# A change to a kernel

A Trainium2 kernel in raw Bass. Each change is traced through the code before it is run; then its result is given, and at the end why.

## The inputs

From the reference program:

~~~python
D_MODEL = 1024
BATCH = 1
SEQ = 256
DEPTH = 1
N_META = 16
D_MIX = D_MODEL
D_HYENA = D_MIX // 2
D_HGRN = D_MIX - D_HYENA
HYENA_ORDER = 2
SHORT_CONV = 3
FILTER_EMB = 33
FILTER_BANDS = (FILTER_EMB - 1) // 2
FILTER_HIDDEN = 64
DECAY_TARGET = 1e-2
FAST_DECAY_PCT = 0.3
SLOW_DECAY_PCT = 1.5
HGRN_HEAD_DIM = 128
HGRN_HEADS = D_HGRN // HGRN_HEAD_DIM
CHUNK = 64
N_GROUPS = 8
EXPERTS_PER_GROUP = 8
N_EXPERTS = N_GROUPS * EXPERTS_PER_GROUP
TOP_K = 2
D_EXPERT = D_MODEL // 2
MOE_BLOCK = 128
D_HYENA_PROJ = (HYENA_ORDER + 1) * D_HYENA
D_HGRN_PROJ = 5 * D_HGRN
D_IN_PROJ = D_HYENA_PROJ + D_HGRN_PROJ
EPS = 1e-6
DEPTH_2 = 2
N_MEM = 256
N_BRANCH = 5
BRANCH_WIDTH = D_MODEL // 2
N_HEADS = 4
HEAD_DIM = BRANCH_WIDTH // N_HEADS
SB_BLOCK = 128
GMLP_BLOCK = 128
GM_GROUPS = 4
CONV_WIDTH = 4
ROPE_BASE = 10000.0
_first_inputs = second_inputs
_narrow_inputs = second_inputs
_drawn_inputs = setup_inputs
def setup_inputs(seed=0):
    out = dict(first_inputs(seed))
    for name, value in second_inputs(seed + 1).items():
        if name != "x":
            out[name + "_2"] = value
    return out
def setup_inputs(seed=0):
    import zlib
    import numpy as np
    out = dict(_drawn_inputs(seed))
    spreads = {}
    factors = {'lb_bwd': 4.615,
     'b_fgate_2': 26.088,
     'hgrn_norm': 3.975,
     'filt_freq': 3.375,
     'hyena_norm': 2.772,
     'norm_ffn': 3.011}
    for name, (base, spread) in spreads.items():
        noise = np.random.default_rng([zlib.crc32(name.encode()), seed]).standard_normal(out[name].shape)
        drawn = base * np.exp(spread * noise) if base else spread * noise
        out[name] = jnp.asarray(drawn.astype(out[name].dtype))
    for name, factor in factors.items():
        out[name] = (out[name] * factor).astype(out[name].dtype)
    return out
~~~

## The kernel

This version passes the check below. Parts that the changes do not touch are left out, as marked.

~~~python
import math
from contextlib import ExitStack
import numpy as np
import concourse.bass as bass
from concourse import mybir
F32 = mybir.dt.float32
I32 = mybir.dt.int32
ALU = mybir.AluOpType
ACT = mybir.ActivationFunctionType
AX = mybir.AxisListType.X
P = 128
D = 1024
KD = D // P
SEQ = 256
META = 16
T = META + SEQ
HALF = D // 2
HY = 3 * HALF // P
HG = 5 * HALF // P
CH = 64
PADT = (-META) % CH
TP = T + PADT
NCH = TP // CH
NF = T
TW = [P, P, T - 2 * P]
NE, NG, EPG = 64, 8, 8
CAP = 32
GRP = 4
NGRP = NE // GRP
FE = HALF
LAYERS = 2
NH, HD = 4, 128
NC2 = SEQ // CH
NBR = 5
EPS = 1e-6
MAGIC = 12582912.0
TWO_PI_HI = 6.28125
TWO_PI_LO = 2 * math.pi - 6.28125
BIG = 1e30
SCALE = HD ** -0.5
WSLOT = 4096
RING = 6
RING1 = 4
SHARED_W = 28300
class Pack:
    def __init__(self):
        self.parts, self.at, self.n = [], {}, 0
    def add(self, name, a):
        a = np.asarray(a, np.float32)
        full = np.zeros((P, a.shape[1]), np.float32)
        full[: a.shape[0]] = a
        self.at[name] = (self.n, a.shape[1])
        self.parts.append(full)
        self.n += a.shape[1]
    def array(self):
        return np.ascontiguousarray(np.concatenate(self.parts, axis=1))
def tiles_of(a):
    out = np.zeros((3 * P, a.shape[1]), np.float32)
    out[: a.shape[0]] = a
    return out.reshape(3, P, -1).transpose(1, 0, 2).reshape(P, -1)
# ... lines 61 to 97 left out
def filter_constants():
    c = Pack()
    th = np.pi * (2 * np.arange(NF) + 1) / (2 * T)
    ang = np.arange(T)[:, None] * th[None, :]
    c.add("cos", tiles_of(np.cos(ang)))
    c.add("sin", tiles_of(np.sin(ang)))
    c.add("icos", tiles_of(np.cos(ang).T / T))
    c.add("isin", tiles_of(np.sin(ang).T / T))
    return c
def filter_features():
    c = Pack()
    f = np.float32
    pos = np.arange(T, dtype=f)
    t = (pos / f(T - 1)).astype(f)
    bands = np.linspace(1e-4, 15, 16, dtype=f)
    ang = (f(2.0 * math.pi / T) * pos[:, None] * bands[None, :]).astype(f)
    z = np.concatenate([t[:, None], np.cos(ang), -np.sin(ang)], axis=-1)
    c.add("features", z.T)
    deltas = np.abs(np.linspace(math.log(1e-2) / 1.5, math.log(1e-2) / 0.3, HALF, dtype=f))
    c.add("window", tiles_of(np.exp(-t[:, None] * deltas[None, :])))
    return c
def cols(v):
    v = np.asarray(v)
    return v.reshape(-1, P).T
# ... lines 122 to 136 left out
def layer_params(a, l):
    c = Pack()
    c.add("norm_pre", cols(a["norm_pre_2"][l]))
    c.add("norm_post", cols(a["norm_post_2"][l]))
    c.add("mem_norm", cols(a["mem_norm_2"][l]))
    c.add("conv_q", cols(a["conv_q_2"][l]))
    c.add("conv_k", cols(a["conv_k_2"][l]))
    c.add("b_i", np.asarray(a["b_igate_2"][l])[:, None])
    c.add("b_f", np.asarray(a["b_fgate_2"][l])[:, None])
    return c
class Chain:
    def __init__(self, eng, sem):
        self.eng, self.sem, self.base, self.n = eng, sem, 0, 0
    def tick(self, ins):
        self.n += 1
        ins.then_inc(self.sem, 1)
    def link(self, ins):
        self.tick(ins)
        self.eng.wait_ge(self.sem, self.base + self.n)
    def turn(self, i, per, start):
        self.base, self.n = start + i * per, 0
    def end_turn(self, per):
        assert self.n == per, (self.sem, self.n)
class Layout:
    def __init__(self, arena, at=0):
        self.arena, self.at = arena, at
    def take(self, *dims):
        n = int(np.prod(dims))
        v = self.arena[:, self.at:self.at + n]
        self.at += n
        if len(dims) == 2:
            v = v.rearrange("p (a b) -> p a b", b=dims[1])
        elif len(dims) == 3:
            v = v.rearrange("p (a b c) -> p a b c", b=dims[1], c=dims[2])
        return v
def norm_squares(act, src, squares, done):
    act.activation(squares, src, ACT.Square).then_inc(done, 1)
def norm_sum(pe, ones, squares, n, out, done):
    for k in range(n):
        last = pe.matmul(out, ones, squares[:, k, :], start=(k == 0), stop=(k == n - 1))
    last.then_inc(done, 1)
def norm_rstd(act, chain, out, total, width, eps, done):
    chain.link(act.activation(out, total, ACT.Ln, bias=eps, scale=1.0 / width))
    act.activation(out, out, ACT.Exp, scale=-0.5).then_inc(done, 1)
def build_program(nc, d, spot, stop_after=None):
    with ExitStack() as ctx:
        named = {}
        def sem(name):
            if name not in named:
                named[name] = nc.alloc_semaphore(name)
            return named[name]
        ring = ctx.enter_context(nc.sbuf_tensor("ring", [P, RING, WSLOT], F32))
        arena = ctx.enter_context(nc.sbuf_tensor("arena", [P, SHARED_W], F32))
        rounds = ctx.enter_context(nc.sbuf_tensor("rounds", [P, 2], I32))
        pos_i = ctx.enter_context(nc.sbuf_tensor("pos_i", [P, SEQ], I32))
        ps = ctx.enter_context(nc.psum_tensor("ps", [P, 8, 512], F32))
# ... lines 193 to 201 left out
        def C(name, rows=P):
            at, w = spot["shape"][name]
            return const[0:rows, at:at + w]
        def P1(name, i=None, rows=P):
            at, w = spot["first"][name]
            return param1[0:rows, at:at + w] if i is None else param1[0:rows, at + i:at + i + 1]
# ... lines 208 to 221 left out
        def xr(v):
            return v.rearrange("p a b -> p (a b)")
# ... lines 224 to 233 left out
        UNITS = [("mem_k", "strip"), ("mem_v", "nat"), ("xa_q", "strip"), ("xa_z", "strip"),
# ... lines 235 to 238 left out
        UNIT_AT = {n: i for i, (n, _) in enumerate(UNITS)}
        JOB_AT, at = {}, 0
        JOB_ENDS = []
# ... lines 242 to 245 left out
        PAIRS = KD * NBR
        MERGE_AT = at
# ... lines 248 to 250 left out
        OUT_AT = at
# ... lines 252 to 254 left out
        JOBS = at
        NU = len(JOB_ENDS)
# ... lines 257 to 323 left out
        JEXPS = at
        ACT_LINKS = 17
        DVE_LINKS = 281
        def P2(name, i=0, rows=P):
            at, w = spot["layer"][name]
            return param2[0:rows, at + i:at + i + 1]
        def halves(v, par):
            return v.rearrange("p (a r t) -> p a r t", r=2, t=CH)[:, :, par, :]
        def evacuated(eng, l, j):
            eng.wait_ge(sem(f"job_out{j % 2}"), l * (JOBS // 2) + j // 2 + 1)
        def unit_evacuated(eng, l, name):
            j = JOB_ENDS[UNIT_AT[name]]
            evacuated(eng, l, j - 2)
            evacuated(eng, l, j - 1)
        def layers_sync(sp):
            sp.dma_start(pos_i[:, :], d["positions"].partition_broadcast(P)).then_inc(sem("in_pos"), 16)
            with sp.Fori(0, LAYERS) as l:
                w2 = d["w_layers"]
                for u in range(NU):
# ... lines 343 to 346 left out
                    else:
                        sp.wait_ge(sem("job"), l * JOBS + JOB_ENDS[u - RING])
                    width = 3072 if len(UNITS) <= u < len(UNITS) + PAIRS // 2 else WSLOT
                    sp.dma_start(ring[:, s, 0:width], w2[bass.ds(l * NU + u, 1), :, 0:width].rearrange("a p n -> (a p) n")).then_inc(sem(f"w3_in{s}"), 16)
                    if u == RING - 1:
                        sp.wait_ge(sem("layer_open"), l + 1)
                        for dst, name in ((param2, "param2"), (xr(w_if), "w_if"), (xr(gm_ws), "gm_ws")):
                            sp.dma_start(dst, d[name][bass.ds(l, 1)].rearrange("a p n -> (a p) n")).then_inc(sem("in_layer"), 16)
                        sp.dma_start(xr(mem_t), d["mem"]).then_inc(sem("in_mem"), 16)
                        sp.dma_start(xr(gm_rows), d["gm_rows"][bass.ds(l, 1), :].rearrange("a n -> (a n)").partition_broadcast(P)).then_inc(sem("in_rows"), 16)
            sp.wait_ge(sem("x_out"), LAYERS * 1)
            sp.dma_start(d["out"].rearrange("(k p) t -> p k t", p=P), x_tok).then_inc(sem("out"), 16)
            sp.wait_ge(sem("out"), 16)
        def layers_pe(pe):
            pe.sem_inc(sem("slots_open"), 1)
            pe.sem_inc(sem("layer_open"), 1)
            with pe.Fori(0, LAYERS) as l:
                def w(name, per, k):
                    pe.wait_ge(sem(name), l * per + k)
                def unit_in(u):
                    w(f"w3_in{u % RING}", 16 * NU // RING, 16 * (u // RING + 1))
                def bank_free(j):
                    w(f"job_out{j % 2}", JOBS // 2, j // 2)
# ... lines 370 to 398 left out
                def xa_logits(hd):
                    if hd >= 2:
                        w("xa_e", 2 * NH, 2 * hd - 2)
                    for st in range(2):
                        last = pe.matmul(ps[:, 2 + hd % 2, st * SEQ:(st + 1) * SEQ], xa_q[:, hd, st * P:(st + 1) * P], mem_k[:, hd, :], start=True, stop=True)
                    last.then_inc(sem("xl_ps"), 1)
# ... lines 405 to 423 left out
                def sb_logits(hd):
                    w("sb_zc", NH, hd - 1) if hd >= 2 else None
                    for kt in range(2):
                        last = pe.matmul(ps[:, 2 + hd % 2, kt * SEQ:(kt + 1) * SEQ], b_k[:, hd, kt * P:(kt + 1) * P], b_q[:, hd, :], start=True, stop=True)
                    last.then_inc(sem("sz_ps"), 1)
# ... lines 429 to 463 left out
                for hd in range(NH):
# ... lines 465 to 499 left out
                    last.then_inc(sem("mo_ps"), 1)
                def head_norm(src, tag):
                    for i in range(2):
                        last = pe.matmul(ps[:, 2 + i, :], mean_of, xr(src[:, 2 * i:2 * i + 2, :]), start=True, stop=True)
                    last.then_inc(sem(f"{tag}_mean"), 1)
                    w(f"{tag}_sq", 1, 1)
                    for i in range(2):
                        last = pe.matmul(ps[:, 4 + i, :], mean_of, xr(hn_sq[:, 2 * i:2 * i + 2, :]), start=True, stop=True)
                    last.then_inc(sem(f"{tag}_var"), 1)
# ... lines 509 to 521 left out
                w("mlh_r", 1, 1)
                for i, src in enumerate((b_q, b_q, b_k, b_k)):
                    pe.matmul(ps[:, 2 + i, :], C("rot"), xr(src[:, 2 * (i % 2):2 * (i % 2) + 2, :]), start=True, stop=True).then_inc(sem("rr_ps"), 1)
                w("rt_rot", 4, 4)
                for hd in range(NH):
# ... lines 527 to 563 left out
                for p in range(PAIRS):
# ... lines 565 to 568 left out
                    if n == 3 and c == 0:
                        w("rt_y", 1, 1)
                    t = ring[:, u % RING, (p % 2) * 1536:(p % 2 + 1) * 1536].rearrange("p (k m) -> p k m", m=P)
                    j = MERGE_AT + 2 * p
                    bank_free(j)
# ... lines 574 to 581 left out
                for i in range(KD):
                    u = len(UNITS) + PAIRS // 2 + i // 4
                    if i % 4 == 0:
                        unit_in(u)
                    t = ring[:, u % RING, :].rearrange("p (s k m) -> p s k m", s=4, k=KD)
                    j = OUT_AT + i
                    bank_free(j)
# ... lines 589 to 591 left out
                w("post_sq", 1, 1)
                pe.sem_inc(sem("slots_open"), 1)
                norm_sum(pe, ones, post_sq, KD, ps[:, 2, 0:SEQ], sem("ss_post"))
                w("x_out", 1, 1)
                pe.sem_inc(sem("layer_open"), 1)
        def layers_act(act):
            act.wait_ge(sem("rope_arg"), 1)
            act.activation(xr(rope), xr(rope), ACT.Sin).then_inc(sem("rope"), 1)
            lc = Chain(act, sem("act_layer_chain"))
            per = ACT_LINKS
            with act.Fori(0, LAYERS) as l:
                lc.turn(l, per, 0)
                link = lc.link
                def w(name, per, k):
                    act.wait_ge(sem(name), l * per + k)
                def take(name, dst, scale=None):
                    kind = UNITS[UNIT_AT[name]][1]
                    for i in range(4 if kind == "strip" else 2):
                        j = JOB_AT[name] + i
                        w("job", JOBS, j + 1)
                        src = ps[:, j % 2, 0:SEQ] if kind == "strip" else ps[:, j % 2, :]
                        if name == "ml_v":
                            src = src.rearrange("p (h n) -> p h n", h=NH)
                        if scale:
                            ins = act.mul(dst(i), src, scale)
                        else:
                            ins = act.copy(dst(i), src)
                        ins.then_inc(sem(f"job_out{j % 2}"), 1)
                def exps(name):
                    for i in range(4):
                        j = JOB_AT[name] + i
                        w("job", JOBS, j + 1)
                        act.activation(esig[:, j % 2, :], ps[:, j % 2, 0:SEQ], ACT.Exp, scale=-1.0).then_inc(sem("jexp"), 1)
# ... lines 625 to 682 left out
                for hd in range(NH):
# ... lines 684 to 689 left out
                    for c in range(NC2):
                        par, tt = c % 2, c // 2
                        v = ml_d[CH * par:CH * (par + 1), tt, :]
                        act.activation(v, v, ACT.Exp, bias=ml_col[CH * par:CH * (par + 1), tt * 4 + hd:tt * 4 + hd + 1]).then_inc(sem("ml_de"), 1)
                def head_norm(src, tag):
                    w(f"{tag}_c", 1, 1)
                    act.activation(xr(hn_sq), xr(src), ACT.Square).then_inc(sem(f"{tag}_sq"), 1)
                    w(f"{tag}_var", 1, 1)
                    link(act.activation(xr(hn_r), ps[:, 4:6, :].rearrange("p a b -> p (a b)"), ACT.Ln, bias=eps))
                    act.activation(xr(hn_r), xr(hn_r), ACT.Exp, scale=-0.5).then_inc(sem(f"{tag}_r"), 1)
# ... lines 700 to 728 left out
        def layers_dve(dve):
# ... lines 730 to 747 left out
            start, per = vc.n, DVE_LINKS
            with dve.Fori(0, LAYERS) as l:
                vc.turn(l, per, start)
                def w(name, per, k):
                    dve.wait_ge(sem(name), l * per + k)
                def gates(name, dst, silu=True):
                    for i in range(4):
                        j = JOB_AT[name] + i
                        w("jexp", JEXPS, JEXP_AT[name] + i + 1)
                        e = esig[:, j % 2, :]
                        out = sem(f"job_out{j % 2}")
                        link(dve.tensor_scalar(e, e, 1.0, None, ALU.add))
                        if silu:
                            link(dve.reciprocal(e, e))
                            dve.tensor_tensor(dst[:, i, :], ps[:, j % 2, 0:SEQ], e, ALU.mult).then_inc(out, 1)
                        else:
                            dve.reciprocal(dst[:, i, :], e).then_inc(out, 1)
                w("mem_r", 1, 1)
                w("in_layer", 48, 48)
# ... lines 767 to 805 left out
                for i in range(8):
                    name, tap = ("ml_q", "conv_q") if i < 4 else ("ml_k", "conv_k")
                    evacuated(dve, l, JOB_AT[name] + i % 4)
                    dst = (ml_q if i < 4 else ml_k)[:, i % 4, :]
                    link(dve.tensor_scalar(dst, wide[:, i, 0:SEQ], P2(tap, i % 4), None, ALU.mult))
                    for t in range(1, 4):
                        ins = dve.scalar_tensor_tensor(dst, wide[:, i, t:t + SEQ], P2(tap, 4 * t + i % 4), dst, ALU.mult, ALU.add)
                        if i == 7 and t == 3:
                            ins.then_inc(sem("ml_conv"), 1)
                        else:
                            link(ins)
                gates("ml_o", ml_o, silu=False)
# ... lines 818 to 831 left out
                def by_chunk(v):
                    return v.rearrange("p (c t) -> p c t", t=CH)
                def over(v):
                    return v.unsqueeze(2).to_broadcast([4, NC2, CH])
# ... lines 836 to 857 left out
                for hd in range(NH):
# ... lines 859 to 885 left out
                    dve.tensor_tensor(halves(ml_q[:, hd, :], 1), ps[:, 3, 0:P].rearrange("p (a t) -> p a t", t=CH), halves(ml_qd, 1),
                                      ALU.mult).then_inc(sem("ml_h"), 1)
                def head_norm(src, tag):
                    w(f"{tag}_mean", 1, 1)
                    dve.tensor_tensor(xr(src), xr(src), ps[:, 2:4, :].rearrange("p a b -> p (a b)"), ALU.subtract).then_inc(sem(f"{tag}_c"), 1)
                    w(f"{tag}_c", 1, 1)
                    w(f"{tag}_r", 1, 1)
                    link(dve.tensor_tensor(xr(src), xr(src), xr(hn_r), ALU.mult))
                w("ml_h", NH, NH)
                head_norm(ml_q, "mlh")
# ... lines 896 to 917 left out
                gates("rt_z", y_all[:, 3])
                for i, src in enumerate((b_q, b_q, b_k, b_k)):
                    s = src[:, 2 * (i % 2):2 * (i % 2) + 2, :]
                    w("rr_ps", 4, i + 1)
                    t = rt_t[:, i % 2, :].rearrange("p (h t) -> p h t", h=2)
# ... lines 923 to 947 left out
                for p in range(PAIRS):
# ... lines 949 to 954 left out
                    w("job", JOBS, j + 2)
                    out = e if n else merged[:, c, :]
                    dve.tensor_tensor(out, ps[:, (j + 1) % 2, 0:SEQ], e, ALU.mult).then_inc(sem(f"job_out{(j + 1) % 2}"), 1)
                    evacuated(dve, l, j + 1)
                    if n:
                        dve.tensor_tensor(merged[:, c, :], merged[:, c, :], e, ALU.add).then_inc(sem("merged"), 1)
                    else:
                        dve.nop().then_inc(sem("merged"), 1)
                    w("merged", PAIRS, p + 1)
# ... lines 964 to 985 left out
        decay = m6.take(2, NCH)
        head_sq = m6.take(4, T)
        assert m6.at <= 2 * WSLOT
        e1 = Layout(arena, free_at)
        xn = e1.take(2, D)
        router = e1.take(KD, NG + NE)
        logits = e1.take(2, NG + NE)
        pick = e1.take(2, NE)
        slot_of = e1.take(2, NE)
        chosen = e1.take(2, NE)
        small = e1.take(24, 16)
        onehot = e1.take(2, P)
        weighted = e1.take(2, P)
        xg = e1.take(KD, P)
        back = e1.take(SEQ)
        gate_e = e1.take(FE)
        mid = e1.take(FE)
        mid_t = e1.take(FE // P, P)
        y_slot = e1.take(D)
        assert e1.at <= SHARED_W
        x_tok = h[:, :, META:T]
        an = a[:, :, 0:SEQ]
        def xr(v):
            return v.rearrange("p a b -> p (a b)")
        block_one = nc.Block()
        block = block_one.__enter__()
        def job_evacuated(eng, j):
            eng.wait_ge(sem(f"strip_out{j % 2}"), j // 2 + 1)
        def strip_at(j):
            return ps[:, j % 2, 0:T]
        @block.sync
        def _(sp):
            sp.dma_start(const, d["const"]).then_inc(sem("in_const"), 16)
            sp.dma_start(param1, d["param1"]).then_inc(sem("in_param1"), 16)
            sp.dma_start(feat[0:33, 0:T], d["features"][0:33, 0:T]).then_inc(sem("in_feat"), 16)
            sp.dma_start(fw1[0:33, :], d["filt_w1"]).then_inc(sem("in_feat"), 16)
            sp.dma_start(fw2[0:64, :], d["filt_w2"]).then_inc(sem("in_feat"), 16)
            sp.dma_start(xr(h), d["h"]).then_inc(sem("in_h"), 16)
            sp.dma_start(fw3[0:64, :, :], d["filt_w3"].rearrange("k (a b) -> k a b", b=HALF)).then_inc(sem("in_w3"), 16)
            sp.dma_start(xr(window), d["features"][:, T:T + 3 * HALF]).then_inc(sem("in_w3"), 16)
            sp.dma_start(four.rearrange("p a b c -> p (a b c)"), d["fourier"]).then_inc(sem("in_four"), 16)
            for u in range(10):
                if u >= RING1:
                    sp.wait_ge(sem("strip"), 4 * (u - RING1 + 1))
                sp.dma_start(ring[:, u % RING1, :], d["w_first"][u]).then_inc(sem(f"w1_in{u % RING1}"), 16)
            sp.wait_ge(sem("xn"), 16)
            sp.dma_start(xr(router), d["router"]).then_inc(sem("in_router"), 16)
            sp.wait_ge(sem("rounds"), 1)
            n_rounds = sp.value_load(rounds[0:1, 0:1], min_val=1, max_val=SEQ // CAP)
            with sp.Fori(0, n_rounds) as r:
                with sp.Fori(0, NGRP) as g:
                    for v in range(12):
                        s = (v + 2) % RING
                        sp.wait_ge(sem("unit_free"), (r * NGRP + g) * 12 + v + 1)
                        if v < 8:
                            src = d["w_gate" if v < 4 else "w_up"][bass.ds(g * GRP, GRP), (v % 4) * 2 * P:(v % 4 + 1) * 2 * P, :]
                            for k in range(2):
                                sp.dma_start(ring[:, s, k * 2048:(k + 1) * 2048].rearrange("p (e n) -> p e n", n=FE),
                                             src[:, k * P:(k + 1) * P, :].rearrange("e p n -> p e n")).then_inc(sem(f"w2_in{s}"), 16)
                        else:
                            src = d["w_down"][bass.ds(g * GRP, GRP), (v - 8) * P:(v - 7) * P, :]
                            for k in range(2):
                                sp.dma_start(ring[:, s, k * 2048:(k + 1) * 2048].rearrange("p (e n) -> p e n", n=D),
                                             src[2 * k:2 * k + 2].rearrange("e p n -> p e n")).then_inc(sem(f"w2_in{s}"), 16)
            if stop_after == "experts":
                sp.wait_ge(sem("x_final"), 8)
                sp.dma_start(d["out"].rearrange("(k p) t -> p k t", p=P), x_tok).then_inc(sem("out"), 16)
                sp.wait_ge(sem("out"), 16)
        @block.tensor
        def _(pe):
            def strip(j, unit, s, rhs, n):
                if j % 4 == 0:
                    pe.wait_ge(sem(f"w1_in{unit % RING1}"), 16 * (unit // RING1 + 1))
                if j >= 2:
                    job_evacuated(pe, j - 2)
                w = ring[:, unit % RING1, :].rearrange("p (s k m) -> p s k m", s=4, k=KD)
                for k in range(KD):
                    last = pe.matmul(ps[:, j % 2, 0:n], w[:, s, k, :], rhs(k), start=(k == 0), stop=(k == KD - 1))
                last.then_inc(sem("strip"), 1)
            pe.wait_ge(sem("in_feat"), 48)
            pe.matmul(ps[0:64, 2, 0:T], fw1[0:33, :], zT[0:33, :], start=True, stop=True).then_inc(sem("hid"), 1)
            pe.wait_ge(sem("sq_mix"), 1)
            pe.wait_ge(sem("in_const"), 16)
            norm_sum(pe, ones, a, KD, ps[:, 3, 0:T], sem("ss_mix"))
            pe.wait_ge(sem("hid_act"), 1)
            pe.matmul(ps[0:64, 2, 0:T], fw2[0:64, :], hid[0:64, :], start=True, stop=True).then_inc(sem("hid"), 1)
            pe.wait_ge(sem("hid_act"), 2)
            pe.wait_ge(sem("in_w3"), 32)
            n = 0
            for tt in range(3):
                for c in range(4):
                    if n >= 4:
                        pe.wait_ge(sem("filt"), n - 3)
                    pe.matmul(ps[0:TW[tt], 4 + n % 4, :], hid[0:64, tt * P:tt * P + TW[tt]], fw3[0:64, c, :],
                              start=True, stop=True).then_inc(sem("filt_ps"), 1)
                    n += 1
            pe.wait_ge(sem("in_four"), 16)
            pe.wait_ge(sem("filt_sd"), 4)
            n = 0
            for o in range(2):
                for part, basis in ((0, cosm), (1, sinm)):
                    for ft in range(3):
                        if n >= 4:
                            pe.wait_ge(sem("spectrum"), n - 3)
                        else:
                            pe.wait_ge(sem("filt"), 12)
                        for tt in range(3):
                            last = pe.matmul(ps[0:TW[ft], 4 + n % 4, :], basis[0:TW[tt], tt, ft * P:ft * P + TW[ft]],
                                             filt[0:TW[tt], tt, 2 * part + o, :], start=(tt == 0), stop=(tt == 2))
                        last.then_inc(sem("spectrum_ps"), 1)
                        n += 1
            pe.wait_ge(sem("normed_mix"), KD)
            for j in range(HY + HG):
                strip(j, j // 4, j % 4, lambda k: a[:, k, :], T)
            for o in range(2):
                pe.wait_ge(sem("z"), 4 * (o + 1))
                if o == 0:
                    pe.wait_ge(sem("spectrum"), 12)
                for tt in range(3):
                    if tt == 2:
                        pe.wait_ge(sem("zt"), 3 * o + 1)
                    for c in range(4):
                        last = pe.transpose(ps[0:TW[tt], 2 + tt % 2, c * P:(c + 1) * P], conv[:, c, tt * P:tt * P + TW[tt]], ident)
                    last.then_inc(sem("zt_ps"), 1)
                pe.wait_ge(sem("zt"), 3 * (o + 1))
                for ft in range(3):
                    n = 3 * o + ft
                    if n >= 2:
                        pe.wait_ge(sem("yf"), n - 1)
                    for part, basis in ((0, cosm), (1, sinm)):
                        for tt in range(3):
                            last = pe.matmul(ps[0:TW[ft], 4 + 2 * (n % 2) + part, :], basis[0:TW[tt], tt, ft * P:ft * P + TW[ft]],
                                             zt[0:TW[tt], tt, :], start=(tt == 0), stop=(tt == 2))
                    last.then_inc(sem("uf_ps"), 1)
                pe.wait_ge(sem("yf"), 3 * (o + 1))
                for c in range(4):
                    if c >= 2:
                        pe.wait_ge(sem("z"), 4 * (o + 1) + c - 1)
                    for ft in range(3):
                        for part, basis in ((0, icos), (1, isin)):
                            last = pe.matmul(ps[:, 2 + c % 2, 0:T], yf[0:TW[ft], ft, part, c * P:(c + 1) * P],
                                             basis[0:TW[ft], ft, :], start=(ft == 0 and part == 0), stop=(ft == 2 and part == 1))
                    last.then_inc(sem("conv_ps"), 1)
            for c in range(NCH):
                job_evacuated(pe, 26)
                job_evacuated(pe, 27)
                if c >= 2:
                    pe.wait_ge(sem("vt"), c - 1)
                elif c == 0:
                    pe.wait_ge(sem("z"), 12)
                for hd in range(NH):
                    last = pe.transpose(ps[0:CH, 4 + c % 2, hd * P:(hd + 1) * P], hg[:, 12 + hd, c * CH:(c + 1) * CH], ident)
                last.then_inc(sem("vt_ps"), 1)
            pe.wait_ge(sem("sq_hy"), 1)
            job_evacuated(pe, HY + HG - 2)
            norm_sum(pe, ones, padded4, 4, ps[:, 0, 0:T], sem("ss_hy"))
            for it in range(2 * NH):
                hd, bwd = it // 2, it % 2
                b = it % 2
                out = 5 + hd % 2
                pe.wait_ge(sem("scan_in"), it + 1)
                if it >= 1:
                    pe.wait_ge(sem("scores"), it)
                    pe.wait_ge(sem("keys_t"), it)
                if it == 0:
                    pe.wait_ge(sem("vt"), NCH)
                for c in range(NCH):
                    last = pe.matmul(ps[0:CH, 2, c * CH:(c + 1) * CH], f_kk[:, b, c * CH:(c + 1) * CH],
                                     f_q[:, b, c * CH:(c + 1) * CH], start=(c == 0), stop=(c == NCH - 1), skip_group_check=True)
                last.then_inc(sem("scores_ps"), 1)
                for i in range(NCH - 1):
                    c = i + bwd
                    last = pe.transpose(ps[0:CH, 3, i * P:(i + 1) * P], f_kd[:, b, c * CH:(c + 1) * CH], ident)
                last.then_inc(sem("keys_ps"), 1)
                pe.wait_ge(sem("keys_t"), it + 1)
                if it >= 1:
                    pe.wait_ge(sem("state"), it)
                for i in range(NCH - 1):
                    c = i + bwd
                    last = pe.matmul(ps[:, 4, i * P:(i + 1) * P], kd_t[0:CH, i, :], vt[0:CH, c, hd * P:(hd + 1) * P],
                                     start=(i == 0), stop=(i == NCH - 2), skip_group_check=True)
                last.then_inc(sem("state_ps"), 1)
                pe.wait_ge(sem("scores"), it + 1)
                pe.wait_ge(sem("state"), it + 1)
                if hd >= 2 and not bwd:
                    pe.wait_ge(sem("head"), hd - 1)
                for c in range(NCH):
                    last = pe.matmul(ps[:, out, c * CH:(c + 1) * CH], vt[0:CH, c, hd * P:(hd + 1) * P],
                                     sc_m[0:CH, b, c * CH:(c + 1) * CH], start=(c == 0 and not bwd), stop=False, skip_group_check=True)
                    if c != (NCH - 1 if bwd else 0):
                        i = c if bwd else c - 1
                        last = pe.matmul(ps[:, out, c * CH:(c + 1) * CH], states[:, b, i * P:(i + 1) * P],
                                         f_qe[:, b, c * CH:(c + 1) * CH], start=False, stop=False, skip_group_check=True)
                last.then_inc(sem("scan_ps"), 1)
            for hd in range(NH):
                if hd == 0:
                    pe.wait_ge(sem("sq_head"), 1)
                pe.matmul(ps[:, [2, 3, 4, 7][hd], 0:T], ones, head_sq[:, hd, :], start=True, stop=True).then_inc(sem("ss_head"), 1)
            pe.wait_ge(sem("mixed_hg"), NH)
            pe.wait_ge(sem("mixed_hy"), NH)
            pe.sem_inc(sem("unit_free"), 4)
            for j in range(HY + HG, HY + HG + KD):
                strip(j, j // 4, j % 4, lambda k: conv[:, k, META:T] if k < 4 else hg[:, k - 4, TP - SEQ:TP], SEQ)
            pe.wait_ge(sem("sq_ffn"), 1)
            pe.sem_inc(sem("unit_free"), 2)
            norm_sum(pe, ones, a[:, :, 0:SEQ], KD, ps[:, 2, 0:SEQ], sem("ss_ffn"))
            pe.wait_ge(sem("normed_ffn"), KD)
            n = 0
            for tt in range(2):
                for k in range(KD):
                    if n >= 4:
                        pe.wait_ge(sem("xn"), n - 3)
                    pe.transpose(ps[:, 3 + n % 4, 0:P], a[:, k, tt * P:(tt + 1) * P], ident).then_inc(sem("xn_ps"), 1)
                    n += 1
            pe.wait_ge(sem("in_router"), 16)
            for tt in range(2):
                for k in range(KD):
                    last = pe.matmul(ps[:, 7, tt * (NG + NE):(tt + 1) * (NG + NE)], a[:, k, tt * P:(tt + 1) * P], router[:, k, :],
                                     start=(k == 0), stop=(k == KD - 1))
            last.then_inc(sem("logits_ps"), 1)
            pe.wait_ge(sem("chosen"), 1)
            pe.matmul(ps[:, 7, 0:NE], C("before"), chosen[:, 0, :], start=True, stop=True)
            pe.matmul(ps[:, 7, NE:2 * NE], ones, chosen[:, 0, :], start=True, stop=False)
            pe.matmul(ps[:, 7, NE:2 * NE], C("before"), chosen[:, 1, :], start=False, stop=True)
            pe.matmul(ps[:, 7, 2 * NE:3 * NE], ones, chosen[:, 0, :], start=True, stop=False)
            pe.matmul(ps[:, 7, 2 * NE:3 * NE], ones, chosen[:, 1, :], start=False, stop=True).then_inc(sem("slots_ps"), 1)
            pe.wait_ge(sem("rounds"), 1)
            n_rounds = pe.value_load(rounds[0:1, 0:1], min_val=1, max_val=SEQ // CAP)
            with pe.Fori(0, n_rounds) as r:
                with pe.Fori(0, NGRP) as g:
                    it = pe.snap(r * NGRP + g)
                    pe.wait_ge(sem("onehot"), it + 1)
                    for k in range(KD):
                        for tt in range(2):
                            last = pe.matmul(ps[:, 4 + k // 4, (k % 4) * P:(k % 4 + 1) * P], xn[:, tt, k * P:(k + 1) * P],
                                             onehot[:, tt, :], start=(tt == 0), stop=(tt == 1))
                    last.then_inc(sem("gather_ps"), 1)
                    for tt in range(2):
                        last = pe.transpose(ps[:, 7, tt * P:(tt + 1) * P], weighted[:, tt, :], ident)
                    last.then_inc(sem("back_ps"), 1)
                    pe.wait_ge(sem("xg"), 2 * it + 2)
                    for v in range(8):
                        s = (v + 2) % RING
                        pe.wait_ge(sem(f"w2_in{s}"), it * 64 + (v // RING + 1) * 32)
                        w = ring[:, s, :].rearrange("p (k e n) -> p k e n", k=2, n=FE)
                        for k in range(2):
                            for e in range(GRP):
                                last = pe.matmul(ps[CAP * e:CAP * (e + 1), v // 4, :], xg[:, (v % 4) * 2 + k, CAP * e:CAP * (e + 1)],
                                                 w[:, k, e, :], start=(v % 4 == 0 and k == 0), stop=(v % 4 == 3 and k == 1))
                        last.then_inc(sem("unit_free"), 1)
                    pe.wait_ge(sem("mid"), it + 1)
                    for c in range(FE // P):
                        last = pe.transpose(ps[:, 6, c * P:(c + 1) * P], mid[:, c * P:(c + 1) * P], ident)
                    last.then_inc(sem("mid_ps"), 1)
                    pe.wait_ge(sem("mid_t"), it + 1)
                    for v in range(8, 12):
                        s = (v + 2) % RING
                        pe.wait_ge(sem(f"w2_in{s}"), it * 64 + (v // RING + 1) * 32)
                        w = ring[:, s, :].rearrange("p (e n) -> p e n", n=D)
                        for half in range(2):
                            for e in range(GRP):
                                last = pe.matmul(ps[CAP * e:CAP * (e + 1), 2 + half, :], mid_t[:, v - 8, CAP * e:CAP * (e + 1)],
                                                 w[:, e, half * 512:(half + 1) * 512], start=(v == 8), stop=(v == 11))
                        last.then_inc(sem("unit_free"), 1)
                    pe.wait_ge(sem("y_slot"), 2 * it + 2)
                    for k in range(KD):
# ... lines 1252 to 1257 left out
        def _(act):
# ... lines 1259 to 1272 left out
            act.activation(lb[:, :, 0, :], lb[:, :, 0, :], ACT.Exp).then_inc(sem("lb_exp"), 1)
            for j in range(HY + HG):
                act.wait_ge(sem("strip"), j + 1)
                if j < HY:
                    if j == 0:
                        act.wait_ge(sem("edges"), 1)
# ... lines 1279 to 1281 left out
                elif 24 <= j < 28:
                    act.wait_ge(sem("hg_zero"), 1)
                    act.copy(hg[:, j - HY, PADT:TP], strip_at(j)).then_inc(sem(f"strip_out{j % 2}"), 1)
                else:
                    act.activation(sig[:, j % 2, :], strip_at(j), ACT.Exp, scale=-1.0).then_inc(sem("strip_exp"), 1)
            for c in range(NCH):
# ... lines 1288 to 1293 left out
            for it in range(2 * NH):
# ... lines 1295 to 1301 left out
                act.activation(f_kd[:, b, :], f_kd[:, b, :], ACT.Exp).then_inc(sem("scan_exp"), 1)
                last_of = f_cum[:, b, 0:TP:CH] if it % 2 else f_cum[:, b, CH - 1:TP:CH]
                act.activation(decay[:, b, :], last_of, ACT.Exp).then_inc(sem("scan_exp"), 1)
                act.wait_ge(sem("keys_ps"), it + 1)
# ... lines 1306 to 1313 left out
            act.wait_ge(sem("strip_out0"), 20)
# ... lines 1315 to 1321 left out
            act.wait_ge(sem("rounds"), 1)
            n_rounds = act.value_load(rounds[0:1, 0:1], min_val=1, max_val=SEQ // CAP)
            with act.Fori(0, n_rounds) as r:
                with act.Fori(0, NGRP) as g:
                    it = act.snap(r * NGRP + g)
                    act.wait_ge(sem("back_ps"), it + 1)
                    act.copy(back, ps[:, 7, 0:SEQ]).then_inc(sem("back"), 1)
                    act.wait_ge(sem("unit_free"), it * 12 + 6 + 4)
                    act.activation(gate_e, ps[:, 0, :], ACT.Exp, scale=-1.0).then_inc(sem("gate_exp"), 1)
                    act.wait_ge(sem("mid_ps"), it + 1)
# ... lines 1332 to 1337 left out
        def _(dve):
# ... lines 1339 to 1366 left out
            for rows, tiles in ((P, slice(0, 2)), (TW[2], slice(2, 3))):
                fwd = filt[0:rows, tiles, 0:2, :].rearrange("p t o n -> p t (o n)")
                bwd = filt[0:rows, tiles, 2:4, :].rearrange("p t o n -> p t (o n)")
                dve.tensor_tensor(bwd, fwd, bwd, ALU.subtract).then_inc(sem("filt_sd"), 1)
                dve.wait_ge(sem("filt_sd"), 1 if rows == P else 3)
                dve.scalar_tensor_tensor(fwd, fwd, 2.0, bwd, ALU.mult, ALU.subtract).then_inc(sem("filt_sd"), 1)
            raw = P1("lb").rearrange("p (d r h) -> p d r h", d=2, r=2)
# ... lines 1374 to 1380 left out
            dve.memset(hg[:, 0:1, 0:1], 0.0).then_inc(sem("hg_zero"), 1)
            for j in range(HY + HG):
                if j < HY:
                    job_evacuated(dve, j)
                    src = padded[:, j % 4, :]
                    y = conv[:, j, :]
                    link(dve.tensor_scalar(y, src[:, 0:T], P1("conv_w", j), P1("conv_b", j), ALU.mult, ALU.add))
                    link(dve.scalar_tensor_tensor(y, src[:, 1:T + 1], P1("conv_w", HY + j), y, ALU.mult, ALU.add))
                    dve.scalar_tensor_tensor(y, src[:, 2:T + 2], P1("conv_w", 2 * HY + j), y, ALU.mult, ALU.add).then_inc(sem("convolved"), 1)
                    if j < 4:
                        dve.wait_ge(sem("convolved"), j + 1)
                        dve.nop().then_inc(sem("z"), 1)
                elif not 24 <= j < 28:
                    dve.wait_ge(sem("strip_exp"), j - HY + 1 - (4 if j >= 28 else 0))
                    e = sig[:, j % 2, :]
                    y = hg[:, j - HY, PADT:TP]
                    link(dve.tensor_scalar(e, e, 1.0, None, ALU.add))
                    out = sem(f"strip_out{j % 2}")
                    if 16 <= j < 24:
                        dve.reciprocal(y, e).then_inc(out, 1)
                    else:
                        link(dve.reciprocal(e, e))
                        dve.tensor_tensor(y, strip_at(j), e, ALU.mult).then_inc(out, 1)
# ... lines 1404 to 1436 left out
            for it in range(2 * NH):
# ... lines 1438 to 1443 left out
                dve.wait_ge(sem("log_f"), it + 1)
                order = slice(None, None, -1) if bwd else slice(None)
                cum, rel = f_cum[:, b, :], f_rel[:, b, :]
                link(dve.tensor_tensor_scan(cum[:, order], C("run"), f_lf[:, b, :][:, order], 0.0, ALU.mult, ALU.add))
                c3 = cum.rearrange("p (c t) -> p c t", t=CH)
                mid_at, end_at = (CH - 1 - CH // 2, 0) if bwd else (CH // 2, CH - 1)
                tick(dve.tensor_tensor(rel.rearrange("p (c t) -> p c t", t=CH), c3, c3[:, :, mid_at:mid_at + 1].to_broadcast([P, NCH, CH]), ALU.subtract))
                dve.tensor_tensor(f_kd[:, b, :].rearrange("p (c t) -> p c t", t=CH), c3[:, :, end_at:end_at + 1].to_broadcast([P, NCH, CH]), c3,
# ... lines 1452 to 1457 left out
                dve.wait_ge(sem("scores_ps"), it + 1)
                mask = C("anticausal" if bwd else "causal", CH).unsqueeze(1).to_broadcast([CH, NCH, CH])
                dve.tensor_tensor(sc_m[0:CH, b, :].rearrange("p (c t) -> p c t", t=CH), ps[0:CH, 2, 0:TP].rearrange("p (c t) -> p c t", t=CH),
                                  mask, ALU.mult).then_inc(sem("scores"), 1)
# ... lines 1462 to 1464 left out
                if bwd:
# ... lines 1466 to 1470 left out
                    dve.tensor_copy(hg[:, 4 + hd, PADT:TP], ps[:, 5 + hd % 2, PADT:TP]).then_inc(sem("head"), 1)
                else:
                    link(dve.tensor_copy(st[:, 0, :], u[:, 0, :]))
                    for i in (1, 2):
# ... lines 1475 to 1481 left out
            for c in range(KD):
                j = HY + HG + c
                dve.wait_ge(sem("strip"), j + 1)
                dve.tensor_tensor(h[:, c, META:T], h[:, c, META:T], ps[:, j % 2, 0:SEQ], ALU.add).then_inc(sem(f"strip_out{j % 2}"), 1)
            dve.wait_ge(sem("ss_ffn"), 1)
# ... lines 1487 to 1489 left out
            for n in range(2 * KD):
                dve.wait_ge(sem("xn_ps"), n + 1)
                dve.tensor_copy(xn[:, n // KD, (n % KD) * P:(n % KD + 1) * P], ps[:, 3 + n % 4, 0:P]).then_inc(sem("xn"), 1)
            def sm(i, n=8):
                return small[:, 2 * i:2 * i + 2, 0:n]
            def bc(v, n):
                return v.to_broadcast([P, 2, n])
            def first_max(values, best, hot, t1):
                link(dve.tensor_reduce(best, values, AX, ALU.max))
                link(dve.tensor_tensor(t1, values, bc(best, 8), ALU.is_ge))
                link(dve.tensor_scalar(t1, t1, -64.0, 64.0, ALU.mult, ALU.add))
                link(dve.tensor_tensor(t1, t1, eight, ALU.add))
                link(dve.tensor_reduce(hot[:, :, 0:1], t1, AX, ALU.min))
                link(dve.tensor_copy(first, hot[:, :, 0:1]))
                link(dve.tensor_tensor(hot, eight, bc(first, 8), ALU.is_equal))
# ... lines 1505 to 1531 left out
            def spread(out, per_expert):
                for tt in range(2):
                    ins = dve.tensor_tensor(out[:, tt, :].rearrange("p (g e) -> p g e", g=NG), g_hot[:, tt, :].unsqueeze(2).to_broadcast([P, NG, EPG]),
                                            per_expert[:, tt, :].unsqueeze(1).to_broadcast([P, NG, EPG]), ALU.mult)
                    link(ins)
# ... lines 1537 to 1546 left out
            dve.wait_ge(sem("rounds"), 1)
            n_rounds = dve.value_load(rounds[0:1, 0:1], min_val=1, max_val=SEQ // CAP)
            mc = Chain(dve, sem("expert_chain"))
            per = 4
            slots = C("slots").unsqueeze(1).to_broadcast([P, GRP, CAP])
            with dve.Fori(0, n_rounds) as r:
                with dve.Fori(0, NGRP) as g:
                    it = dve.snap(r * NGRP + g)
                    mc.turn(it, per, 0)
                    for tt in range(2):
                        mc.tick(dve.tensor_tensor(onehot[:, tt, :].rearrange("p (e s) -> p e s", e=GRP), slots,
                                                  slot_of[:, tt, bass.ds(g * GRP, GRP)].unsqueeze(2).to_broadcast([P, GRP, CAP]), ALU.is_equal))
                    dve.wait_ge(mc.sem, mc.base + mc.n)
                    for tt in range(2):
                        ins = dve.tensor_tensor(weighted[:, tt, :].rearrange("p (e s) -> p e s", e=GRP), onehot[:, tt, :].rearrange("p (e s) -> p e s", e=GRP),
                                                pick[:, tt, bass.ds(g * GRP, GRP)].unsqueeze(2).to_broadcast([P, GRP, CAP]), ALU.mult)
                    ins.then_inc(sem("onehot"), 1)
                    dve.wait_ge(sem("gather_ps"), it + 1)
# ... lines 1565 to 1570 left out
                    dve.wait_ge(sem("gated"), it + 1)
                    dve.wait_ge(sem("unit_free"), it * 12 + 6 + 8)
                    dve.tensor_tensor(mid, gate_e, ps[:, 1, :], ALU.mult).then_inc(sem("mid"), 1)
                    dve.wait_ge(sem("unit_free"), it * 12 + 6 + 12)
                    for half in range(2):
                        dve.tensor_copy(y_slot[:, half * 512:(half + 1) * 512], ps[:, 2 + half, :]).then_inc(sem("y_slot"), 1)
# ... lines 1577 to 1595 left out
        nc.all_engine_barrier()
        with nc.Block() as block:
            @block.sync
            def _(sp):
                layers_sync(sp)
            @block.tensor
            def _(pe):
                layers_pe(pe)
            @block.scalar
            def _(act):
                layers_act(act)
            @block.vector
            def _(dve):
                layers_dve(dve)
INPUTS = ["const", "fourier", "features", "param1", "filt_w1", "filt_w2", "filt_w3", "h", "w_first", "router",
          "w_gate", "w_up", "w_down", "positions", "mem", "w_layers", "param2", "w_if", "gm_ws", "gm_rows"]
def strips(w):
    w = np.asarray(w)
    n = w.shape[1] // P
    return w.reshape(KD, P, n, P).transpose(2, 1, 0, 3).reshape(n, P, KD * P)
def units(s):
    return s.reshape(-1, 4, P, KD * P).transpose(0, 2, 1, 3).reshape(-1, P, WSLOT)
def layout(a):
# ... lines 1619 to 1625 left out
    out["w_first"] = np.concatenate([units(strips(a["w_in"][0])), units(strips(a["w_out"][0]))])
    router = np.concatenate([a["w_router_group"][0], a["w_router_expert"][0].reshape(D, NE)], axis=1)
    out["router"] = router.reshape(KD, P, NG + NE).transpose(1, 0, 2).reshape(P, -1)
    for n in ("w_gate", "w_up", "w_down"):
        out[n] = a[n][0]
    out["positions"] = a["positions_2"].reshape(SEQ)
# ... lines 1632 to 1655 left out
def kernel(stop_after=None, **inputs):
    import concourse.bacc as bacc
    from concourse.bass_utils import run_bass_kernel_spmd
    arrays, spot = layout({k: np.asarray(v) for k, v in inputs.items()})
    nc = bacc.Bacc("TRN2", target_bir_lowering=False, num_devices=1)
    send, d = {}, {}
    for name in INPUTS:
        v = np.ascontiguousarray(arrays[name])
        send[f"in_{name}"] = v
        d[name] = nc.dram_tensor(f"in_{name}", v.shape, mybir.dt.from_np(v.dtype), kind="ExternalInput").ap()
    d["out"] = nc.dram_tensor("out", (D, SEQ), F32, kind="ExternalOutput").ap()
# ... lines 1667 to 1670 left out
~~~

## The check

Each version is built for the chip and then run in the instruction-level simulator with its race detector on. The run must end, and the outputs must be finite and agree with the reference within bounds. A version can fail by a data race, a semaphore race, a deadlock, NaN or inf, wrong values, a read of memory that it has not written, or a refusal by the build. The simulator fills memory that was never written with NaN and refuses most reads of bytes that still belong to an earlier tile.

## Change 1, to the kernel above

~~~diff
--- before.py
+++ after.py
@@ -1028,25 +1028,28 @@
                 if u >= RING1:
                     sp.wait_ge(sem("strip"), 4 * (u - RING1 + 1))
                 sp.dma_start(ring[:, u % RING1, :], d["w_first"][u]).then_inc(sem(f"w1_in{u % RING1}"), 16)
-            sp.wait_ge(sem("xn"), 16)
-            sp.dma_start(xr(router), d["router"]).then_inc(sem("in_router"), 16)
+            def expert_unit(v, g, free):
+                s = (v + 2) % RING
+                sp.wait_ge(sem("unit_free"), free + v + 1)
+                for k in range(2):
+                    if v < 8:
+                        src = d["w_gate" if v < 4 else "w_up"][bass.ds(g * GRP, GRP), ((v % 4) * 2 + k) * P:((v % 4) * 2 + k + 1) * P, :]
+                        dst = ring[:, s, k * 2048:(k + 1) * 2048].rearrange("p (e n) -> p e n", n=FE)
+                    else:
+                        src = d["w_down"][bass.ds(g * GRP + 2 * k, 2), (v - 8) * P:(v - 7) * P, :]
+                        dst = ring[:, s, k * 2048:(k + 1) * 2048].rearrange("p (e n) -> p e n", n=D)
+                    sp.dma_start(dst, src.rearrange("e p n -> p e n")).then_inc(sem(f"w2_in{s}"), 16)
+            for v in range(12):
+                if v == RING:
+                    sp.wait_ge(sem("xn"), 16)
+                    sp.dma_start(xr(router), d["router"]).then_inc(sem("in_router"), 16)
+                expert_unit(v, 0, 0)
             sp.wait_ge(sem("rounds"), 1)
             n_rounds = sp.value_load(rounds[0:1, 0:1], min_val=1, max_val=SEQ // CAP)
-            with sp.Fori(0, n_rounds) as r:
-                with sp.Fori(0, NGRP) as g:
-                    for v in range(12):
-                        s = (v + 2) % RING
-                        sp.wait_ge(sem("unit_free"), (r * NGRP + g) * 12 + v + 1)
-                        if v < 8:
-                            src = d["w_gate" if v < 4 else "w_up"][bass.ds(g * GRP, GRP), (v % 4) * 2 * P:(v % 4 + 1) * 2 * P, :]
-                            for k in range(2):
-                                sp.dma_start(ring[:, s, k * 2048:(k + 1) * 2048].rearrange("p (e n) -> p e n", n=FE),
-                                             src[:, k * P:(k + 1) * P, :].rearrange("e p n -> p e n")).then_inc(sem(f"w2_in{s}"), 16)
-                        else:
-                            src = d["w_down"][bass.ds(g * GRP, GRP), (v - 8) * P:(v - 7) * P, :]
-                            for k in range(2):
-                                sp.dma_start(ring[:, s, k * 2048:(k + 1) * 2048].rearrange("p (e n) -> p e n", n=D),
-                                             src[2 * k:2 * k + 2].rearrange("e p n -> p e n")).then_inc(sem(f"w2_in{s}"), 16)
+            with sp.Fori(1, n_rounds * NGRP) as it:
+                g = sp.snap(it % NGRP)
+                for v in range(12):
+                    expert_unit(v, g, it * 12)
             if stop_after == "experts":
                 sp.wait_ge(sem("x_final"), 8)
                 sp.dma_start(d["out"].rearrange("(k p) t -> p k t", p=P), x_tok).then_inc(sem("out"), 16)
@@ -1097,6 +1100,7 @@
             pe.wait_ge(sem("normed_mix"), KD)
             for j in range(HY + HG):
                 strip(j, j // 4, j % 4, lambda k: a[:, k, :], T)
+            pe.sem_inc(sem("unit_free"), 2)
             for o in range(2):
                 pe.wait_ge(sem("z"), 4 * (o + 1))
                 if o == 0:
@@ -1183,7 +1187,7 @@
                 pe.matmul(ps[:, [2, 3, 4, 7][hd], 0:T], ones, head_sq[:, hd, :], start=True, stop=True).then_inc(sem("ss_head"), 1)
             pe.wait_ge(sem("mixed_hg"), NH)
             pe.wait_ge(sem("mixed_hy"), NH)
-            pe.sem_inc(sem("unit_free"), 4)
+            pe.sem_inc(sem("unit_free"), 2)
             for j in range(HY + HG, HY + HG + KD):
                 strip(j, j // 4, j % 4, lambda k: conv[:, k, META:T] if k < 4 else hg[:, k - 4, TP - SEQ:TP], SEQ)
             pe.wait_ge(sem("sq_ffn"), 1)
~~~

### Trace

**Step 1, the hunks.**
- Hunk 1, `sync`: the `xn` wait and the router load move behind the first six expert units. A helper `expert_unit(v, g, free)` takes over waiting on `unit_free` and filling ring slot `(v + 2) % RING` with two DMAs on `w2_in{s}`. Trip 0 is peeled in front of the `rounds` wait. The nested loops become `Fori(1, n_rounds * NGRP)` with `g = it % NGRP`.
- Hunk 2, `tensor`: a new `pe.sem_inc(sem("unit_free"), 2)` stands right after the 32 input strips.
- Hunk 3, `tensor`: the increment after `mixed_hg` and `mixed_hy` falls from 4 to 2.

**Step 2, peeled units and addresses.** For `v` = 0..5 the slots are 2, 3, 4, 5, 0, 1, and for 6..11 the same again. Old gate source rows were `(v % 4) * 256` to `+256`, then split by `k` into 128 rows; new rows are `((v % 4) * 2 + k) * P` to `+P`. For v=3, k=1 both give rows 896:1024. For down, the old code took 4 experts and then `src[2k:2k+2]`; the new code takes `bass.ds(g * GRP + 2 * k, 2)`, the same experts. With g=15, k=1 that starts at 62 and ends at 64, in bounds. Destination halves of 2048 words are unchanged: 4 x 512 or 2 x 1024. Same bytes, same shapes.

**Step 3, the flattened loop.** Old flat index is `r * NGRP + g`, NGRP = 16. New `it` runs 1 to `n_rounds * 16 - 1`, with trip 0 peeled. it=1: g=1, waits 13..24. it=16: g=0, waits 193..204. Last trip for n_rounds=8: it=127, g=15, waits 1525..1536. These equal the old `(r * NGRP + g) * 12 + v + 1`. `n_rounds` is at least 1, so the range is never reversed. `w2_in{s}` receives 32 per unit and 64 per trip, and PE waits `it * 64 + (v // RING + 1) * 32`: at it=0, 32 then 64; at it=1, 96 then 128. Counts agree.

**Step 4, does the moved order deadlock?** At `v == RING` the queue waits on `xn` ≥ 16. PE makes the transposes behind `xn` with no need of `w2_in`. After the router load, v=6 waits for `unit_free` ≥ 7, which PE posts after its expert unit 0. That unit needs `onehot`, hence routing and `in_router`, which has been issued by then. v=11 waits for 12, reached after PE unit 5, whose slot 1 was filled by v=5. Only afterwards does sync wait on `rounds`, which PE itself waited on earlier. No cycle appears in the printed lines.

**Step 5, the semaphore totals.** Pre-loop increments are now 2 + 2 + 2 = 6, formerly 4 + 2. The consumers `it * 12 + 6 + 4`, `+ 8` and `+ 12` keep their meaning. All increments come from PE.

**Step 6, who holds slots 4, 5, 0 and 1 at their fills?** v=2 and v=3 wait for 3 and 4, so they need the second increment, which follows `mixed_hg` ≥ 4 and `mixed_hy` ≥ 4, as before. v=4 and v=5 need 5 and 6, after `sq_ffn`, behind the output strips in slots 0 and 1 (units 8 and 9). Their `unit_free` gates are the old ones. Whether scratch such as `head_sq` sits in slots 4 and 5 is only suggested by `assert m6.at <= 2 * WSLOT`; its base is left out. The `unit_free` gates did not weaken.

**Step 7, who holds slots 2 and 3 at theirs?** HY + HG = 12 + 20 = 32 strips, so w_in is units 0..7. Unit 6 (strips 24..27) is in slot 2 and unit 7 (strips 28..31) in slot 3. Units 8 and 9 go to slots 0 and 1. Once strip 31 has finished, both slots are dead as weights. Is strip 31 known to have finished when the new increment lands?

The PE order is: strip 31's eight matmuls, `last.then_inc(sem("strip"), 1)`, then `pe.sem_inc(sem("unit_free"), 2)`. There is no wait between them. The last waits are those inside `strip`: for j=30 `job_evacuated(pe, 28)`, for j=31 `job_evacuated(pe, 29)`. These prove strips up to 29 complete. Nothing proves 30 and 31.

**Step 8, what does the bare increment mean?** The Trainium skill's PSUM page separates engine instructions from sequencer-only ones, semaphore operations among them, and says the sequencer waits for earlier instructions only to be dispatched. An increment standing alone behind a matmul can fire while that matmul is in flight, so it is no completion signal. Matmuls completing in program order does not help, because this increment is not attached to a matmul.

**Step 9, does sync have another edge?** In the w_first loop sync waits `strip` ≥ `4 * (u - RING1 + 1)`: u=4 gives 4, u=9 gives 24. So it knows strips 0..23 at most. Next comes `expert_unit(0, 0, 0)` with `unit_free` ≥ 1: slot 2's readers, strips 24..27, are covered because PE passed `job_evacuated(pe, 29)` before incrementing. Then `expert_unit(1, 0, 0)` with `unit_free` ≥ 2, met by the same increment of 2, writes both halves of `ring[:, 3, :]`. Strips 30 and 31 read `ring[:, 3, :]` as weights for `s` = 2 and 3, that is columns 2048:4096, the half that `k = 1` overwrites. The old code could not do this: its increment of 4 came after `mixed_hg` and `mixed_hy`, results downstream of every strip. The removed coverage includes those waits.

The DMA's first-byte latency may hide the overlap in time, but no semaphore orders the read before the write.

**Step 10, other early users of slots 2 and 3.** Several layouts are left out, so scratch placed there during the convolution or scan cannot be judged. The finding does not need it.

**Step 11, weighing.** Loop arithmetic, semaphore counts, addresses and the absence of deadlock hold. The early release of slot 3 rests on a bare sequencer increment with strips 30 and 31 unproven, a missing order present on every schedule. The forecast is that the race detector reports the write into ring slot 3 against the PE weight read. The remaining doubt is whether the simulator treats the standalone increment as following PE completion.

Verdict before the run: it fails with a data race (chance of passing: 24 in 100).

### Result

The version failed with a data race.

~~~text
RaceCondition: Single-core race (core 0)
WRITE(ring) without proper synchronization with prior op READ(ring) which is PE instruction #299, but this WRITE is only synchronized with PE instructions through #298. The current op is SDMA packets on HWDGE queue of SP (qSPDynamicHW) engines 0,1,2,3,4,5,6,7,8,9,10,11,12,13,14,15 (#22 on engine 0).
Prior Instruction I-616 :  PE Matmult wait:S[strip_out0]>=15 out=[dt.float32@ps_set:[[4096, 128], [1, 272]]] in=[dt.float32@arena_set+5290:[[28300, 128], [1, 272]], dt.float32@ring_set+14336:[[24576, 128], [1, 128]]] start_tensor_calc=True stop_tensor_calc=False tile_size=(128, 128) tile_position=(0, 0) 
Current Instruction I-82 :  SP DMACopy out=[dt.float32@ring_set+14336:[[24576, 128], [512, 4], [1, 512]]] in=[dt.float32@in_w_gate_set+196608:[[512, 128], [524288, 4], [1, 512]]] queue=qSPDynamicHW mode=Copy oob_is_err=True cce_op=AluOpType.bypass single_packet=False ant_dge_precooked=True  update:S[w2_in3]+=16
~~~

## Trying a fix

Steps 7 to 9 found this. PE #299 is strip 30's first matmul, waiting `strip_out0` ≥ 15; offset 14336 is slot 3, column 2048. SP knows PE only through #298. The release needs strips 30 and 31 completed; waiting on PE for `strip` repairs it at its source.

~~~diff
--- before.py
+++ after.py
@@ -1101,4 +1101,5 @@
             for j in range(HY + HG):
                 strip(j, j // 4, j % 4, lambda k: a[:, k, :], T)
+            pe.wait_ge(sem("strip"), HY + HG)
             pe.sem_inc(sem("unit_free"), 2)
             for o in range(2):
~~~

Each strip's last matmul posts `strip`, so a count of 32 proves strips 30 and 31 finished before `unit_free` rises, and SP inherits that order. Every counted increment is already issued, so no deadlock arises, and no total changes. The remaining risk is scratch that a left-out layout may keep in slots 2 or 3 during the convolution or scan, which the earlier release would expose; the two-slot bound on `m6` makes that less likely. Chance of passing: 83 in 100.

The patched version passed the check.

The run confirms that the added wait closes the order; the patched version was not run on a chip. It cures the fault and keeps every hunk. Slot 2 now also waits for strips 30 and 31, which it does not need; a wait for `strip` in `sync` before v=1 would spare it that. The forecast's "makes that less likely" is a guess, since the base of `m6` is left out. No hunk was tested alone.

## Why change 1 failed

The deciding rule is from the Trainium skill's PSUM page: a sequencer-only instruction waits for earlier engine instructions to be dispatched, not completed. Before the change, slot 3 was protected because the increment of 4 came after `mixed_hg` and `mixed_hy`, results downstream of every input strip. A chip has the same missing order; visible corruption there is not run, and DMA latency might hide it.

The trace in hindsight. The forecast was right. Steps 7 to 9 decided it, and they hold. Step 6 left the place of `head_sq` open and step 10 the scratch in slots 2 and 3; the patched version, which keeps the early release, passed, so the simulator finds no further conflict there. Step 11's doubt about the simulator's treatment of a standalone increment is settled by the message: it does not count as following the matmuls.

To carry over. When a standalone `sem_inc` frees a buffer behind engine instructions that read it, find the wait, on the releasing or the refilling side, or an explicit drain on the releasing engine, that proves the last of those reads complete, or attach the increment to the last reading instruction where the engine completes them in order. When such an increment is moved, recount which reads the remaining waits cover.
